# A change to a kernel

A Trainium2 kernel in raw Bass. Each change is traced through the code before it is run; then its result is given, and at the end why.

## The inputs

From the reference program:

~~~python
D_MODEL = 1024
BATCH = 1
SEQ = 128
DEPTH = 1
DEC_BATCH = 1
DEC_SEQ = 1024
PAST_LEN = 256
GRID_W = 64
W_A = 256
W_B = 256
W_C = 512
HEAD_C = 64
H_C = W_C // HEAD_C
D_MIX = W_A + W_B + W_C
CONV_A = 3
CONV_B = 31
LORA_W = 64
LORA_A = 64
N_DIR = 2
OFF_B = 4 * W_A
OFF_C = OFF_B + 3 * W_B
SHIFT_W = 3 * W_C + N_DIR * LORA_W + N_DIR * LORA_A
OFF_G = OFF_C + SHIFT_W
D_IN = OFF_G + W_C
RMS_EPS = 1e-6
LN_EPS = 1e-5
GN_EPS = 64e-5
kernel_name = "hybrid_conv_rwkv7_flow_step"
_drawn_inputs = setup_inputs
def setup_inputs(seed: int = 0) -> dict:
    key = jax.random.key(seed)
    ks = jax.random.split(key, 32)
    nrm = lambda i, shape, s: jax.random.normal(ks[i], shape, jnp.float32) * s
    L = DEPTH
    return {
        'x_prompt': nrm(0, (BATCH, SEQ, D_MODEL), 1.0),
        'x_sample': nrm(1, (DEC_BATCH, DEC_SEQ, D_MODEL), 1.0),
        'c': nrm(2, (DEC_BATCH, D_MODEL), 1.0),
        'state_rwkv': nrm(3, (DEC_BATCH, DEPTH, N_DIR, H_C, HEAD_C, HEAD_C), 0.3),
        'c_ctx': nrm(4, (D_MODEL,), 1.0),
        'ada_w': nrm(5, (L, D_MODEL, 3 * D_MODEL), 0.5 * D_MODEL ** -0.5),
        'ada_b': nrm(6, (L, 3 * D_MODEL), 0.02),
        'g_pre': 1.0 + nrm(7, (L, D_MODEL), 0.05),
        'g_post': 1.0 + nrm(8, (L, D_MODEL), 0.05),
        'w_in': nrm(9, (L, D_MODEL, D_IN), D_MODEL ** -0.5),
        'conv_a': nrm(10, (L, CONV_A, W_A), CONV_A ** -0.5),
        'conv_b': nrm(11, (L, CONV_B, W_B), CONV_B ** -0.5),
        'conv_b_bias': nrm(12, (L, W_B), 0.02),
        'ln_b_g': 1.0 + nrm(13, (L, W_B), 0.05),
        'ln_b_b': nrm(14, (L, W_B), 0.02),
        'mu': jax.random.uniform(ks[15], (L, SHIFT_W), jnp.float32, 0.1, 0.9),
        'w0': jax.random.uniform(ks[16], (L, N_DIR, W_C), jnp.float32, -4.0, 1.0),
        'w2': nrm(17, (L, N_DIR, LORA_W, W_C), 0.1 * LORA_W ** -0.5),
        'a0': nrm(18, (L, N_DIR, W_C), 0.5),
        'a2': nrm(19, (L, N_DIR, LORA_A, W_C), 0.1 * LORA_A ** -0.5),
        'k_k': 0.85 + nrm(20, (L, W_C), 0.05),
        'k_a': 1.0 + nrm(21, (L, W_C), 0.05),
        'r_k': nrm(22, (L, H_C, HEAD_C), 0.1),
        'gn_g': 1.0 + nrm(23, (L, W_C), 0.05),
        'gn_b': nrm(24, (L, W_C), 0.02),
        'w_out': nrm(25, (L, D_MIX, D_MODEL), D_MIX ** -0.5),
    }
def setup_inputs(seed=0):
    import zlib
    import numpy as np
    out = dict(_drawn_inputs(seed))
    spreads = {}
    factors = {'state_rwkv': 7.734,
     'g_post': 3.986,
     'conv_b_bias': 8.0,
     'ln_b_g': 8.0,
     'ln_b_b': 49.869,
     'w2': 4.072,
     'gn_g': 5.306,
     'gn_b': 24.182}
    for name, (base, spread) in spreads.items():
        noise = np.random.default_rng([zlib.crc32(name.encode()), seed]).standard_normal(out[name].shape)
        drawn = base * np.exp(spread * noise) if base else spread * noise
        out[name] = __import__('jax').numpy.asarray(drawn.astype(out[name].dtype))
    for name, factor in factors.items():
        out[name] = (out[name] * factor).astype(out[name].dtype)
    return out
~~~

## The kernel

This version passes the check below. Parts that the changes do not touch are left out, as marked.

~~~python
from contextlib import ExitStack
import concourse.bass as bass
from concourse import mybir
ALU = mybir.AluOpType
ACT = mybir.ActivationFunctionType
F32 = mybir.dt.float32
F32R = mybir.dt.float32r
P = 128
D_MODEL = 1024
KT = D_MODEL // P
SEQ, DEC_SEQ = 128, 1024
GRID_W = 64
ROWS = DEC_SEQ // GRID_W
TP, TS = 2, 132
W = TS + DEC_SEQ + 2
NB = 3
NC = W // NB
D_MIX = 1024
CONV_A, CONV_B = 3, 31
HEAD = 64
C = 64
PAIRS = 4
LEVELS = 6
E_HALF = 0.6065306597126334
RMS_EPS, LN_EPS, GN_EPS, KK_EPS = 1e-6, 1e-5, 64e-5, 1e-12
VEC_ROWS = {}
# ... lines 27 to 33 stand in the diff
N_CB = 2 * CONV_B
N_C = VEC_ROWS["c_ctx"][1] + VEC_ROWS["c"][1]
PIECES = [("gc", 14), ("gc", 15), ("u2", 5), ("u1", 4), ("gb", 6), ("xa", 0), ("cg", 2), ("bg", 1), ("ga", 3),
          ("mix", 7), ("mix", 8), ("mix", 9), ("mix", 10), ("mix", 11), ("mix", 12), ("mix", 13)]
TILES = [kind for kind, _ in PIECES for _ in range(2)]
MIX0 = TILES.index("mix")
MIXES = TILES.count("mix")
RING = 3
PIECE = 2048
N_ADA = KT
GATE_AFTER = 1
GATES = KT // 2
LOADS = [("ada", k) for k in range(KT)]
for _n in range(len(PIECES)):
    LOADS.append(("z", _n))
    if 0 <= _n - GATE_AFTER < GATES:
        LOADS.append(("gate", _n - GATE_AFTER))
HT_BANKS = [(k, TP, P, 0, 0) for k in range(KT)] + \
           [(k, TS + 512 * g, 512, 1 + 4 * g, 1) for g in range(2) for k in range(KT)]
# ... lines 53 to 55 left out
def hybrid_step_kernel(nc, x_prompt, x_sample, c, state_rwkv, c_ctx, ada_w, ada_b, g_pre, g_post, w_in,
                       conv_a, conv_b, conv_b_bias, ln_b_g, ln_b_b, mu, w0, w2, a0, a2, k_k, k_a,
                       r_k, gn_g, gn_b, w_out, y_prompt, y_sample, new_state):
    ctx = ExitStack()
    with ctx:
        def sb(name, *shape):
            return ctx.enter_context(nc.sbuf_tensor(name, [P, *shape], F32))
# ... lines 63 to 69 left out
        def rounded(name, at, *shape):
            return nc.alloc_sbuf_tensor_at(name, [P, *shape], F32R, offset=at)[:, :, :]
        def sem(name):
            return ctx.enter_context(nc.semaphore(name))
        ps = ctx.enter_context(nc.psum_tensor("ps", [P, 8, 512], F32))
        gate_dram = nc.dram_tensor("gate_scratch", [2, D_MODEL], F32, kind="Internal").ap()
        mix_dram = nc.dram_tensor("mix_scratch", [8, P, W], F32, kind="Internal").ap()
        hT = sb("hT", KT, W)
        hT_at = place(hT)
        y = hT[:, 0:4, :]
        q = hT[:, 4:8, :]
        zc = sb("zc", 18, W)
        zc_at = place(zc)
        vT, kT, rT, kkT = (zc[:, 4 * n:4 * n + 4, :] for n in range(4))
        lwT, laT = zc[:, 16, :], zc[:, 17, :]
        zflat = zc[:, :, :].rearrange("p a w -> p (a w)")
        xtok = zflat[:, 0:9 * D_MODEL].rearrange("p (i d) -> p i d", i=9)
        ARENA = 20240
        arena = sb("arena", ARENA)
        arena_at = place(arena)
        vec = sb("vec", N_VEC)
        cb = sb("cb", N_CB)
        cah = sb("cah", 6)
        smod = sb("smod", 16)
        hmu = sb("hmu", 14)
# ... lines 95 to 100 stand in the diff
        eye = sb("eye", P)
        eyes = sb("eyes", C)
        hka = sb("hka", PAIRS)
        oka = sb("oka", PAIRS)
        heads = sb("heads", P)
        tri = sb("tri", 2, 3, C)
        w2s = sb("w2s", 512)
        a2s = sb("a2s", 512)
        def carve(start=0):
            at = [start]
            def take(*shape):
                n = 1
                for s in shape:
                    n *= s
                v = arena[:, at[0]:at[0] + n]
                at[0] += n
                assert at[0] <= ARENA, at[0]
# ... lines 118 to 123 left out
        def cols(name):
            return vec[:, VEC_ROWS[name][0]:VEC_ROWS[name][0] + VEC_ROWS[name][1]]
        def col(name, i):
            return cols(name)[:, i:i + 1]
# ... lines 128 to 130 left out
        ring = take(RING, PIECE)
        take(2, PIECE)
        lo2 = take(4, W)
        raw = take(2, W)
        nsum = take(W)
        ones = take(P)
        back = take(4, P)
        kn = take(W)
        w_rest = rounded("weights_rest", arena_at, RING, PIECE)
        w_round = rounded("weights_rounded", arena_at + 4 * RING * PIECE, 2, PIECE)
        lo2_r = rounded("input_rest_2", arena_at + 4 * (RING + 2) * PIECE, 4, W)
        kk_r = rounded("input_rest_1", zc_at + 4 * 12 * W, 4, W)
        hi_of_h = rounded("input_rounded", hT_at, KT, W)
        lo_full = [kkT[:, k, :] if k < 4 else lo2[:, k - 4, :] for k in range(KT)]
        lo_of_h = [kk_r[:, k, :] if k < 4 else lo2_r[:, k - 4, :] for k in range(KT)]
        T = zc[:, 0:8, :]
# ... lines 147 to 155 stand in the diff
        part1 = ExitStack()
        def sem1(name):
            s = part1.enter_context(nc.semaphore(name))
            sems1.append(s.num)
            return s
        sems1 = []
# ... lines 162 to 168 stand in the diff
        s_wo1 = sem1("weights_rest_ready")
# ... lines 170 to 177 stand in the diff
        s_c = sem1("modulation_landed")
        s_ct = sem1("modulation_transposed")
        s_vt = sem1("vectors_transposed")
# ... lines 181 to 188 stand in the diff
        s_sd = sem1("x_deviation_ready")
        s_xn = sem1("x_normalised")
        s_xt = sem1("x_transposed")
        s_ha = sem1("hT_written_by_act")
        s_z = sem1("tile_projected")
        s_th = sem1("tanh_ready")
        s_glu = sem1("glu_ready")
        s_gb = sem1("gate_b_ready")
        s_xa = sem1("xa_copied")
        s_cx = sem1("cg_times_xa_ready")
        s_bg = sem1("bg_applied")
        s_ya = sem1("ya_ready")
        s_raw = sem1("raw_copied")
        s_sum = sem1("neighbours_summed")
        s_mix = sem1("shift_mixed")
# ... lines 204 to 223 left out
        def dest(m):
            return zc[:, m + 8 if m < 4 else m if m < 8 else m - 8 if m < 12 else m + 4, :]
        def zbanks(j):
            return ps[:, NB * (j % 2):NB * (j % 2) + NB, 0:NC]
        def as3(a):
            return a.rearrange("p (n w) -> p n w", n=NB)
        def read_by(j):
            i = j - TILES.index(TILES[j])
            if TILES[j] == "u2":
                i += TILES.count("gc")
            return {"u2": s_th, "u1": s_glu, "gb": s_gb, "xa": s_xa, "cg": s_cx, "bg": s_bg, "ga": s_ya,
                    "mix": s_raw, "gc": s_gc}[TILES[j]], i + 1
        with nc.Block() as block:
            @block.sync
            def _(sp):
                def flat(a):
                    names = "abcd"[:len(a.shape)]
                    return a if len(names) == 1 else a.rearrange(f"{' '.join(names)} -> ({' '.join(names)})")
                def load_ada(k):
# ... lines 243 to 249 stand in the diff
                    if name == "c":
                        for k in range(RING):
                            load_ada(k)
                sp.dma_start(vb[0:N_CB, :], conv_b.rearrange("a j (h p) -> (a j h) p", p=P)).then_inc(s_vec, 16)
                def spill(first, tiles, ready, count, spilled):
                    sp.wait_ge(ready, count)
                    sp.dma_start(mix_dram[first:first + 2].rearrange("m p w -> p m w"), tiles).then_inc(spilled, 16)
                for n, (kind, k) in enumerate(LOADS):
                    if n >= RING:
                        before, m = LOADS[n - RING]
                        used, per = {"ada": (s_wu, 1), "gate": (s_gu, 1), "z": (s_z, 2)}[before]
                        sp.wait_ge(used, per * (m + 1))
                    slot = ring[:, n % RING, :]
                    if kind == "ada":
                        if k >= RING:
                            load_ada(k)
                    elif kind == "gate":
                        sp.dma_start(slot.rearrange("p (k n) -> p k n", k=2),
                                     ada_w[0, 2 * k * P:2 * (k + 1) * P, 2048:3072].rearrange("(k p) n -> p k n", p=P)).then_inc(s_wl[n % RING], 16)
                    else:
# ... lines 270 to 283 stand in the diff
                        spill(6, T[:, 6:8, :], s_gc, 4, s_sg)
                    if (kind, k) == ("z", MIX0 // 2 + RING):
# ... lines 286 to 292 stand in the diff
            @block.gpsimd
            def _(pool):
                n_pool = [0]
                def link(ins):
                    n_pool[0] += 1
                    ins.then_inc(s_pool, 1)
                    pool.wait_ge(s_pool, n_pool[0])
                link(pool.memset(blocks, 1.0))
                for l in range(7):
                    b = 1 << l
                    m = blocks[:, l, :].rearrange("p (n b) -> p n b", b=b)
                    link(pool.affine_select(out=m, in_=m, compare_op=ALU.is_ge, fill=0.0, base=0,
                                            pattern=[[-b, P // b], [0, b]], channel_multiplier=1))
                    link(pool.affine_select(out=m, in_=m, compare_op=ALU.is_ge, fill=0.0, base=b - 1,
                                            pattern=[[b, P // b], [0, b]], channel_multiplier=-1))
                    if l == 0:
                        pool.tensor_copy(eye[:, :], blocks[:, 0, :]).then_inc(s_const, 1)
                link(pool.tensor_copy(heads[:, :], blocks[:, 6, :]))
                for half in range(2):
                    r = slice(64 * half, 64 * half + 64)
                    link(pool.tensor_copy(eyes[r, :], blocks[r, 0, r]))
                    link(pool.tensor_tensor(lvl[r, :, :], blocks[r, 1:7, r], blocks[r, 0:6, r], ALU.subtract))
                pool.memset(ones[:, :], 1.0 / 256)
                link(pool.memset(triw, 1.0))
                for n, (sign, base) in enumerate(((1, -1), (1, 0), (-1, -1), (-1, 0))):
                    link(pool.affine_select(out=triw[:, n, :], in_=triw[:, n, :], compare_op=ALU.is_ge, fill=0.0,
                                            base=base, pattern=[[sign, P]], channel_multiplier=-sign))
                for d in range(2):
                    for half in range(2):
                        r = slice(64 * half, 64 * half + 64)
                        for slot, kind in enumerate((0, 1, 0)):
                            link(pool.tensor_copy(tri[r, d, slot, :], triw[r, 2 * d + kind, r]))
                for n, e in enumerate((RMS_EPS, LN_EPS, KK_EPS, GN_EPS)):
                    pool.memset(epst[:, n:n + 1], e)
                link(pool.memset(back, 0.0))
                link(pool.affine_select(out=back, in_=back, compare_op=ALU.not_equal, fill=1.0, base=0,
                                        pattern=[[-32, 4], [-16, 2], [0, HEAD]], channel_multiplier=1))
                link(pool.memset(kn[:, 0:16], 0.0))
                for a in (0, TS - 2, W - 2):
                    for v, n in ((hi_of_h, KT), (kk_r, 4), (lo2_r, 4)):
                        last = pool.tensor_copy(v[:, :, a:a + 2], kn[:, 0:2 * n].rearrange("p (k c) -> p k c", c=2))
                last.then_inc(s_const, 1)
                def split_rest(p):
                    slot = ring[:, LOADS.index(("z", p)) % RING, :]
                    pool.wait_ge(s_wh, p + 1)
                    pool.tensor_tensor(w_rest[:, LOADS.index(("z", p)) % RING, :], slot,
                                       w_round[:, p % 2, :].bitcast(F32), ALU.subtract).then_inc(s_wo1, 1)
                for n, (k, at, w, _, s) in enumerate(HT_BANKS):
                    if n == KT + 2:
# ... lines 342 to 345 left out
                    pool.tensor_tensor(lo_of_h[k][:, at:at + w], lo_full[k][:, at:at + w], hi_of_h[:, k, at:at + w].bitcast(F32),
                                       ALU.subtract).then_inc(s_hs[0], 1)
                for j in range(len(TILES)):
# ... lines 349 to 351 left out
                    if m >= 0:
# ... lines 353 to 355 left out
                        pool.tensor_tensor(nsum[:, 1:W - 1], raw[:, m % 2, 0:W - 2], raw[:, m % 2, 2:W], ALU.add).then_inc(s_sum, 1)
            @block.scalar
            def _(act):
# ... lines 359 to 375 left out
                def round_weights(p):
                    n = LOADS.index(("z", p))
                    act.wait_ge(s_wl[n % RING], 16 * (n // RING + 1))
                    if p >= 2:
                        act.wait_ge(s_z, 2 * (p - 1))
                    act.activation(w_round[:, p % 2, :], ring[:, n % RING, :], ACT.Copy).then_inc(s_wh, 1)
                for n in range(len(HT_BANKS)):
                    if n == KT:
                        round_weights(0)
                    k, at, w, _, s = HT_BANKS[n]
                    act.wait_ge(s_xt, n + 1)
                    act.activation(hi_of_h[:, k, at:at + w], ps[:, n % 8, 0:w], ACT.Identity,
                                   bias=shf[:, k, s:s + 1], scale=scl[:, k, s:s + 1]).then_inc(s_ha, 1)
                def kk_norm(a):
# ... lines 390 to 393 left out
                    act.activation(zc[:, 17, :], kT[:, a, :], ACT.Square, scale=col("k_k", a)).then_inc(s_kq, 1)
# ... lines 395 to 438 left out
                    if h and (j + 3) // 2 < len(PIECES):
                        round_weights((j + 3) // 2)
                    if j == MIX0 - 1:
                        layer_norm()
                    if MIX0 + 5 <= j <= MIX0 + 8:
                        kk_norm(j - MIX0 - 5)
                    if j == MIX0 + 13:
                        act.wait_ge(s_mix, 13)
                        act.activation(lwT, lwT, ACT.Tanh).then_inc(s_lwt, 1)
            @block.tensor
            def _(pe):
                pe.wait_ge(s_const, 1)
                pe.wait_ge(s_c, 32)
                pe.transpose(ps[:, 5, 0:N_C], va[0:N_C, :], eye[0:N_C, 0:N_C]).then_inc(s_ct, 1)
                pe.wait_ge(s_smod, 1)
# ... lines 454 to 470 stand in the diff
                        pe.wait_ge(s_sc, 1)
                    if n >= 8:
                        pe.wait_ge(s_hf, n - 7)
                    for i in range(w // P):
                        last = pe.transpose(ps[:, n % 8, P * i:P * i + P], xtok[:, i0 + i, P * k:P * k + P], eye[:, :])
                    last.then_inc(s_xt, 1)
                def layer_norm(step):
                    if step < NB:
                        n = step
                        cut = slice(n * NC, (n + 1) * NC)
                        if n == 0:
                            pe.wait_ge(s_cv, 2)
                        else:
                            pe.wait_ge(s_lx, n)
                        pe.matmul(ps[:, 6, 0:NC], ones[:, :], T[:, 4, cut], start=True, stop=False)
# ... lines 486 to 494 left out
                def kk_norm(a):
                    pe.wait_ge(s_kq, a + 1)
                    for n in range(NB):
# ... lines 498 to 501 left out
                        pe.matmul(ps[32 * a:32 * a + 32, 6 + n % 2, 0:NC], heads[:, 48:80], zc[:, 17, n * NC:(n + 1) * NC],
# ... lines 503 to 505 left out
                for j in range(len(TILES)):
                    p = j // 2
                    cut = slice(P * (j % 2), P * (j % 2) + P)
                    w_hi = w_round[:, p % 2, :].rearrange("p (k n) -> p k n", k=KT)
                    w_lo = w_rest[:, LOADS.index(("z", p)) % RING, :].rearrange("p (k n) -> p k n", k=KT)
# ... lines 511 to 515 left out
                    for b in range(NB):
                        o, cols_b = ps[:, NB * (j % 2) + b, 0:NC], slice(NC * b, NC * (b + 1))
                        if j == 0 and b < 2:
                            pe.wait_ge(s_hf, (2 * KT + 1, len(HT_BANKS))[b])
                            for by in range(2):
                                pe.wait_ge(s_hs[by], rests(by, (2 * KT, len(HT_BANKS))[b]))
                        for k in range(KT):
                            pe.matmul(o, w_hi[:, k, cut], hi_of_h[:, k, cols_b], start=(k == 0), stop=False)
                            pe.matmul(o, w_hi[:, k, cut], lo_of_h[k][:, cols_b], start=False, stop=False)
                            last = pe.matmul(o, w_lo[:, k, cut], hi_of_h[:, k, cols_b], start=False, stop=(k == KT - 1))
                        if b == NB - 1:
                            last.then_inc(s_z, 1)
                        if j == MIX0 or (j == MIX0 + 1 and b == 0):
                            layer_norm(NB * (j - MIX0) + b)
                        if MIX0 + 6 <= j <= MIX0 + 9 and b == 0:
                            kk_norm(j - MIX0 - 6)
                    g = p - GATE_AFTER
                    if j % 2 and 0 <= g < GATES:
# ... lines 534 to 543 stand in the diff
                    for n in range(NB):
                        at = NB * a + n
                        if at >= 2:
                            pe.wait_ge(s_kn, at - 1)
                        pe.matmul(ps[:, 6 + at % 2, 0:NC], back[:, a, :], kn[:, n * NC:(n + 1) * NC],
                                  start=True, stop=True).then_inc(s_kp, 1)
            @block.vector
            def _(dve):
                n_dve = [0]
                def link(ins):
                    n_dve[0] += 1
                    ins.then_inc(s_dve, 1)
                    dve.wait_ge(s_dve, n_dve[0])
                dve.wait_ge(s_ct, 1)
                dve.tensor_copy(vec[:, 0:N_C], ps[:, 5, 0:N_C]).then_inc(s_vc, 1)
                dve.wait_ge(s_vc, 1)
                dve.wait_ge(s_tm, 1)
                link(dve.scalar_tensor_tensor(out=smod[:, :], in0=small[:, 18:34], scalar=1.0, in1=vec[:, 0:16],
                                              op0=ALU.add, op1=ALU.mult))
                dve.tensor_scalar(smod[:, :], smod[:, :], 0.5, None, ALU.mult).then_inc(s_smod, 1)
                dve.wait_ge(s_ss, 9)
                dve.tensor_scalar(ss, ss, 1.0 / D_MODEL, RMS_EPS, ALU.mult, ALU.add).then_inc(s_ms, 1)
                dve.wait_ge(s_sd, 1)
                link(dve.reciprocal(rs, ss))
                for i in range(9):
                    dve.tensor_scalar(xtok[:, i, :], xtok[:, i, :], rs[:, i:i + 1], None, ALU.mult).then_inc(s_xn, 1)
                dve.wait_ge(s_vt, 1)
                dve.tensor_copy(vec[:, N_C:], ps[:, 6, N_C:N_VEC]).then_inc(s_vc, 1)
                dve.wait_ge(s_vt, 2)
                dve.tensor_scalar(cb[:, :], ps[:, 7, 0:N_CB], 0.5, None, ALU.mult)
                dve.wait_ge(s_vc, 2)
                dve.tensor_scalar(cah[:, :], cols("conv_a"), 0.5, None, ALU.mult)
                dve.tensor_scalar(hmu[:, :], cols("mu"), 0.5, None, ALU.mult)
                dve.tensor_scalar(hka[:, :], cols("k_a"), 0.5, None, ALU.mult)
# ... lines 578 to 589 stand in the diff
                for n in range(len(HT_BANKS)):
                    k, at, w, _, s = HT_BANKS[n]
                    dve.wait_ge(s_ha, n + 1)
                    dve.tensor_scalar(lo_full[k][:, at:at + w], ps[:, n % 8, 0:w], scl[:, k, s:s + 1], shf[:, k, s:s + 1],
                                      ALU.mult, ALU.add).then_inc(s_hf, 1)
                    if REST_BY[n] == 1:
                        dve.wait_ge(s_hf, n + 1)
                        dve.tensor_tensor(lo_of_h[k][:, at:at + w], lo_full[k][:, at:at + w], hi_of_h[:, k, at:at + w].bitcast(F32),
                                          ALU.subtract).then_inc(s_hs[1], 1)
                U1 = TILES.index("u1")
                taps_after = dict(zip(range(U1, MIX0), (5, 6, 6, 6, 7, 7, 3, 3, 6, 6, 4, 3)))
                assert sum(taps_after.values()) == 2 * CONV_B
                taps_done = [0]
                def conv_some(n):
                    for _ in range(n):
                        g, tap = divmod(taps_done[0], CONV_B)
# ... lines 606 to 610 left out
                def conv_taps(g, first, last):
                    x, o = T[:, 2 + g, :], T[:, 4 + g, :]
                    order = [CONV_B // 2] + [t for t in range(CONV_B) if t != CONV_B // 2]
                    for t in order[first:last]:
                        w = cb[:, 2 * t + g:2 * t + g + 1]
                        off = t - CONV_B // 2
                        if off == 0:
                            link(dve.tensor_scalar(o, x, w, col("conv_b_bias", g), ALU.mult, ALU.add))
                            continue
                        for at, n, step in ((TP, SEQ, 1), (TS, ROWS, GRID_W)):
# ... lines 621 to 623 left out
                            a, b = at + lo * step, at + hi * step
                            done = dve.scalar_tensor_tensor(out=o[:, a:b], in0=x[:, a + off * step:b + off * step], scalar=w,
                                                            in1=o[:, a:b], op0=ALU.mult, op1=ALU.add)
                        if t == order[-1]:
                            done.then_inc(s_cv, 1)
                        else:
                            link(done)
                def conv_a_half(g):
                    x, o = xa[:, g, :], ya[:, g, :]
                    link(dve.tensor_scalar(o, x, cah[:, 2 + g:3 + g], None, ALU.mult))
                    xg, og = (a[:, TS:TS + DEC_SEQ].rearrange("p (r w) -> p r w", w=GRID_W) for a in (x, o))
                    for t, off in ((0, -1), (2, 1)):
                        w = cah[:, 2 * t + g:2 * t + g + 1]
                        dve.scalar_tensor_tensor(out=o[:, TP:TP + SEQ], in0=x[:, TP + off:TP + SEQ + off], scalar=w,
                                                 in1=o[:, TP:TP + SEQ], op0=ALU.mult, op1=ALU.add)
                        lo, hi = max(0, -off), GRID_W - max(0, off)
                        link(dve.scalar_tensor_tensor(out=og[:, :, lo:hi], in0=xg[:, :, lo + off:hi + off], scalar=w,
                                                      in1=og[:, :, lo:hi], op0=ALU.mult, op1=ALU.add))
                def layer_norm():
                    for n in range(NB):
                        cut = slice(n * NC, (n + 1) * NC)
                        dve.wait_ge(s_lm, n + 1)
                        dve.tensor_tensor(T[:, 0:2, cut], T[:, 4:6, cut],
                                          ps[:, 6, 0:NC].unsqueeze(1).to_broadcast([P, 2, NC]), ALU.subtract).then_inc(s_lx, 1)
                        dve.wait_ge(s_ls, n + 1)
                        link(dve.reciprocal(raw[:, 0, cut], raw[:, 0, cut]))
                        link(dve.tensor_tensor(T[:, 0:2, cut], T[:, 0:2, cut],
                                               raw[:, 0, cut].unsqueeze(1).to_broadcast([P, 2, NC]), ALU.mult))
                    for g in range(2):
                        dve.tensor_scalar(T[:, g, :], T[:, g, :], col("ln_b_g", g), col("ln_b_b", g),
                                          ALU.mult, ALU.add).then_inc(s_lr, 1)
                    for g in range(2):
                        dve.wait_ge(s_lt, g + 1)
                        link(dve.scalar_tensor_tensor(out=T[:, 2 + g, :], in0=T[:, 2 + g, :], scalar=1.0, in1=T[:, g, :],
                                                      op0=ALU.add, op1=ALU.mult))
                        dve.scalar_tensor_tensor(out=T[:, 6 + g, :], in0=T[:, 2 + g, :], scalar=0.25, in1=T[:, 6 + g, :],
                                                 op0=ALU.mult, op1=ALU.mult).then_inc(s_yb, 1)
                def kk_ready():
                    for at in range(NB * PAIRS):
                        a, cut = at // NB, slice(at % NB * NC, at % NB * NC + NC)
                        dve.wait_ge(s_kp, at + 1)
                        dve.scalar_tensor_tensor(out=kkT[:, a, cut], in0=kT[:, a, cut], scalar=col("k_k", a),
                                                 in1=ps[:, 6 + at % 2, 0:NC], op0=ALU.mult, op1=ALU.mult).then_inc(s_kn, 1)
                for j, kind in enumerate(TILES):
                    h, z = j % 2, zbanks(j)
# ... lines 669 to 676 stand in the diff
                        dve.wait_ge(s_th, 5 + h)
                        dve.scalar_tensor_tensor(out=as3(T[:, 2 + h, :]), in0=as3(T[:, h, :]), scalar=1.0, in1=z,
                                                 op0=ALU.add, op1=ALU.mult).then_inc(s_glu, 1)
                    elif kind == "gb":
                        dve.wait_ge(s_th, 7 + h)
                        dve.scalar_tensor_tensor(out=as3(T[:, 6 + h, :]), in0=as3(T[:, 6 + h, :]), scalar=1.0, in1=z,
                                                 op0=ALU.add, op1=ALU.mult).then_inc(s_gb, 1)
                    elif kind == "cg":
# ... lines 685 to 691 stand in the diff
                    elif kind == "ga":
                        dve.wait_ge(s_th, 9 + h)
                        link(dve.scalar_tensor_tensor(out=as3(xa[:, 2 + h, :]), in0=as3(xa[:, 2 + h, :]), scalar=1.0, in1=z,
                                                      op0=ALU.add, op1=ALU.mult))
                        dve.wait_ge(s_bg, h + 1)
                        dve.tensor_tensor(ya[:, h, :], ya[:, h, :], xa[:, 2 + h, :], ALU.mult).then_inc(s_ya, 1)
                    elif kind == "mix":
                        if i == MIXES - 1:
                            kk_ready()
                        dve.wait_ge(s_sum, i + 1)
                        o = dest(i)[:, 1:W - 1]
                        dve.scalar_tensor_tensor(out=o, in0=nsum[:, 1:W - 1], scalar=hmu[:, i:i + 1], in1=o,
                                                 op0=ALU.mult, op1=ALU.add).then_inc(s_mix, 1)
                        if i == 11:
                            dve.wait_ge(s_kd, NB * PAIRS)
                            dve.reciprocal(kn, kn).then_inc(s_kr, 1)
                    elif kind == "gc":
                        dve.wait_ge(s_th, i + 1)
                        dve.scalar_tensor_tensor(out=as3(T[:, 4 + i, :]), in0=as3(T[:, 4 + i, :]), scalar=1.0, in1=z,
                                                 op0=ALU.add, op1=ALU.mult).then_inc(s_gc, 1)
# ... lines 712 to 795 left out
        S = [take(2, PAIRS, C) for _ in range(2)]
# ... lines 797 to 801 left out
        def first(n, d):
            return STARTS[n][d] not in [at for pair in STARTS[:n] for at in pair]
# ... lines 804 to 816 left out
        with nc.Block() as block:
            @block.sync
            def _(sp):
                for d in DIRS:
                    for g, r in enumerate(HALVES):
                        sp.dma_start(sio[r, d], state_in[d, g]).then_inc(q_sl, 16)
                sp.wait_ge(q_fc, 1)
                for d in DIRS:
                    for g, r in enumerate(HALVES):
                        sp.dma_start(state_out[d, g], sio[r, d]).then_inc(q_ns, 16)
                sp.wait_ge(q_ns, 64)
            @block.tensor
            def _(pe):
# ... lines 830 to 895 left out
                def outputs_begin(n):
                    state = S[min(n // PC, 1)]
                    earlier(pe, q_ye, 2 * n)
                    for d, a in BLOCKS_OF:
                        for r in HALVES:
                            pe.matmul(bank(3)[r, d, a, :], state[r, d, a, :], QK[n % 2][r, d, a, 1, :],
                                      start=((d, a) == (0, 0)), stop=False, skip_group_check=True)
                    for d, a in BLOCKS_OF:
                        for r in HALVES:
                            last = pe.matmul(bank(3)[r, d, a, :], VT[n % 2][r, d, a, :], KA[n % 2][r, d, a, 1, :],
                                             start=False, stop=False, skip_group_check=True)
# ... lines 907 to 914 left out
                def outputs_end(n):
                    pe.wait_ge(q_uc, n + 1)
                    for d, a in BLOCKS_OF:
                        for r in HALVES:
                            last = pe.matmul(bank(3)[r, d, a, :], UT[r, d, a, :], TA[n % 2][r, d, a, 1, :],
                                             start=False, stop=((d, a) == (1, PAIRS - 1)), skip_group_check=True)
# ... lines 921 to 1089 left out
            def _(pool):
                for v in (ls, S[0], keep):
                    last = pool.memset(v, 1.0 if v is keep else 0.0)
                for at in (0, TP + SEQ, W - 2):
                    pool.memset(hT[:, :, at:at + 2], 0.0)
# ... lines 1095 to 1098 left out
                def mask_level(n, l):
# ... lines 1100 to 1107 left out
                    pool.tensor_tensor(flat(Um[l % 3]), TA[n % 2][:, :, :, 0, :].rearrange("p d a c -> p (d a) c"),
                                       lvl[:, l, :].unsqueeze(1).to_broadcast([P, 2 * PAIRS, C]), ALU.mult).then_inc(q_um, 1)
# ... lines 1110 to 1113 left out
                def bonus_keys(n):
                    for d in DIRS:
                        pool.wait_ge(q_kd, 2 * n + d + 1)
                        if first(n, d):
                            pool.tensor_tensor(chunk(q, n, d), kd[:, d], chunk(rT, n, d), ALU.mult).then_inc(q_bt, 1)
                        else:
                            pool.tensor_tensor(bt, kd[:, d], chunk(rT, n, d), ALU.mult).then_inc(q_bt, 1)
                            pool.wait_ge(q_bt, 2 * n + d + 1)
                            pool.tensor_tensor(chunk(q, n, d), chunk(q, n, d), bt, ALU.add).then_inc(q_bonus, 1)
# ... lines 1123 to 1135 left out
            def _(dve):
                def wide(name):
                    return cols(name).rearrange("p (d a) -> p d a", d=2).unsqueeze(3).to_broadcast([P, 2, PAIRS, C])
                def by_direction(b):
                    return ps[:, b, :].rearrange("p (a d c) -> p d a c", a=PAIRS, d=2)
                def add_bias(n, which):
                    dve.wait_ge(q_lora, 2 * n + which + 1)
                    dve.tensor_tensor((xw, av)[which], by_direction(4 + which), wide(("w0", "a0")[which]),
                                      ALU.add).then_inc((q_xw, q_xa)[which], 1)
                def sum_decays(n):
                    dve.wait_ge(q_p1, n + 1)
                    earlier(dve, q_dend, 2 * n)
                    dve.tensor_tensor_scan(LA.rearrange("p d a c -> p (d a c)"), keep,
                                           xw.rearrange("p d a c -> p (d a c)"), 0.0, ALU.mult, ALU.add).then_inc(q_cum, 1)
                def split_decays(n):
                    dve.wait_ge(q_cum, n + 1)
                    dve.tensor_tensor(LB[:, 0], LA[:, 0], xw[:, 0], ALU.subtract)
                    dve.tensor_tensor(LB[:, 1], LA[:, 1, :, C - 1:C].to_broadcast([P, PAIRS, C]), LA[:, 1], ALU.subtract).then_inc(q_half, 1)
                    dve.wait_ge(q_half, n + 1)
                    dve.tensor_tensor(LA[:, 1], LB[:, 1], xw[:, 1], ALU.add).then_inc(q_log, 1)
# ... lines 1156 to 1159 left out
                def queries(n):
                    dve.wait_ge(q_exp, 3 * (n + 1))
                    earlier(dve, q_y12, n - 1)
                    for d in DIRS:
                        dve.tensor_tensor(QK[n % 2][:, d, :, 0, :], chunk(kkT, n, d), eB[:, d], ALU.mult).then_inc(q_q, 1)
                        dve.tensor_tensor(QK[n % 2][:, d, :, 1, :], chunk(rT, n, d), eA[:, d], ALU.mult).then_inc(q_q, 1)
# ... lines 1166 to 1170 left out
                def mask(n, slot, product_of, to, done):
                    earlier(dve, (q_y3, q_y12)[slot], n - 1)
                    for d in DIRS:
                        dve.wait_ge(product_of, 2 * n + d + 1)
                        dve.tensor_tensor(to[n % 2][:, d].rearrange("p a s c -> p a (s c)"),
                                          ps[:, 4 + 2 * slot + d, :].rearrange("p (a k) -> p a k", a=PAIRS),
                                          tri[:, d, 0:2, :].rearrange("p s c -> p (s c)").unsqueeze(1).to_broadcast([P, PAIRS, P]),
                                          ALU.mult).then_inc(done, 1)
                def eye8():
                    return eyes[:, :].unsqueeze(1).to_broadcast([P, 2 * PAIRS, C])
# ... lines 1181 to 1193 left out
                def add_state(n):
# ... lines 1195 to 1197 left out
                    dve.tensor_tensor(flat(state), flat(state), flat(bank(2)), ALU.add).then_inc(q_sa, 1)
                def decay_state(n):
# ... lines 1200 to 1202 left out
                    dve.tensor_tensor(flat(state), flat(state),
                                      dend[:, n % 2].rearrange("p d a -> p (d a)").unsqueeze(2).to_broadcast([P, 2 * PAIRS, C]),
                                      ALU.mult).then_inc(q_st, 1)
                def add_outputs(n):
                    dve.wait_ge(q_y3, n + 1)
                    for d in DIRS:
# ... lines 1209 to 1211 left out
                        else:
                            dve.tensor_tensor(yc, yc, bank(3)[:, d], ALU.add).then_inc(q_ye, 1)
# ... lines 1214 to 1264 left out
        take(8 * D_MODEL - 2 * W)
# ... lines 1266 to 1270 left out
        xr = take(XO, D_MODEL)
        gout = take(2, D_MODEL)
        gg = take(2, D_MODEL)
        yab = kkT
        wo = zflat[:, 4 * W:4 * W + 8 * D_MODEL].rearrange("p (k n) -> p k n", k=8)
        wo_hi = rounded("w_out_rounded", zc_at + 4 * 16 * W, 8, D_MODEL)
        wo_lo = rounded("w_out_rest", zc_at + 4 * 4 * W, 8, D_MODEL)
# ... lines 1278 to 1282 left out
        WO_ORDER = (2, 3, 0, 1)
# ... lines 1284 to 1331 left out
        with nc.Block() as block:
            @block.sync
            def _(sp):
                def store(i):
                    sp.wait_ge(s_or, i + 1)
                    sp.dma_start(y_prompt[0] if i == 0 else y_sample[0, P * (i - 1):P * i, :],
                                 xr[:, i % XO, :]).then_inc(s_st2[i % XO], 16)
                def load_gate(b):
                    cut = CUTS[b]
                    sp.dma_start(gt[:, :, cut], mix_dram[4:8, :, cut].rearrange("m p w -> p m w")).then_inc(s_gl[b], 16)
                for c in range(WO_PARTS):
                    at = 2 * P * WO_ORDER[c]
                    sp.dma_start(wo[:, wo_part(c), :],
                                 w_out[0, at:at + 2 * P, :].rearrange("(k p) n -> p k n", p=P)).then_inc(s_wo[c], 16)
                load_gate(0)
                sp.dma_start(yab, mix_dram[0:4].rearrange("m p w -> p m w")).then_inc(s_ab, 16)
                load_gate(1)
                load_gate(2)
                sp.dma_start(gg, gate_dram[:, :].unsqueeze(0).to_broadcast([P, 2, D_MODEL])).then_inc(s_gg, 16)
                for i in range(9):
                    if i >= XO:
                        sp.wait_ge(s_st2[i % XO], 16 * (i // XO))
                    sp.dma_start(xr[:, i % XO, :], x_prompt[0] if i == 0 else x_sample[0, P * (i - 1):P * i, :]).then_inc(s_xr[i % XO], 16)
# ... lines 1355 to 1358 left out
                for i in range(XO):
                    sp.wait_ge(s_st2[i], 16 * 3)
            @block.tensor
            def _(pe):
# ... lines 1363 to 1400 left out
                def output(i):
                    pe.wait_ge(f_yl, needs[i])
                    at = first_col[i]
                    if i >= 2:
                        pe.wait_ge(s_og, i - 1)
                    for n in range(8):
# ... lines 1407 to 1413 left out
                        hi, rest = (v[:, k % 4, at:at + P] for v in (hi, rest))
# ... lines 1415 to 1433 left out
            def _(act):
# ... lines 1435 to 1443 left out
                def affine(n):
                    a, cut = BLOCKS[n]
                    act.wait_ge(f_n, n + 1)
                    act.activation(y[:, a, cut], y[:, a, cut], ACT.Identity, bias=col("gn_b", a), scale=col("gn_g", a)).then_inc(f_af, 1)
                def mean_square(i):
# ... lines 1449 to 1455 left out
                    act.activation(ss2[:, i:i + 1], ss2[:, i:i + 1], ACT.Sqrt, bias=epst[:, 0:1], scale=1.0 / D_MODEL).then_inc(s_os, 1)
# ... lines 1457 to 1499 left out
            def _(pool):
# ... lines 1501 to 1505 left out
                for n, (a, cut) in enumerate(BLOCKS):
                    pool.wait_ge(f_af, n + 1)
                    pool.wait_ge(f_bd, n + 1)
                    pool.tensor_tensor(y[:, a, cut], y[:, a, cut], vT[:, a, cut], ALU.add).then_inc(f_bo, 1)
# ... lines 1510 to 1514 left out
            def _(dve):
                def centre(n):
                    a, cut = BLOCKS[n]
                    dve.wait_ge(f_pm, n + 1)
                    dve.scalar_tensor_tensor(out=y[:, a, cut], in0=ps[:, 4, 0:width(cut)], scalar=-1.0 / HEAD, in1=y[:, a, cut],
                                             op0=ALU.mult, op1=ALU.add).then_inc(f_xc, 1)
# ... lines 1521 to 1536 left out
                def finish(i):
# ... lines 1538 to 1546 left out
                    dve.tensor_tensor(xr[:, slot, :], xr[:, slot, :], gout[:, i % 2, :], ALU.add).then_inc(s_or, 1)
# ... lines 1548 to 1575 left out
_INS = ["x_prompt", "x_sample", "c", "state_rwkv", "c_ctx", "ada_w", "ada_b", "g_pre", "g_post", "w_in",
        "conv_a", "conv_b", "conv_b_bias", "ln_b_g", "ln_b_b", "mu", "w0", "w2", "a0", "a2", "k_k", "k_a",
        "r_k", "gn_g", "gn_b", "w_out"]
_OUTS = [(1, SEQ, D_MODEL), (1, DEC_SEQ, D_MODEL), (1, 1, 2, 8, 64, 64)]
# ... lines 1580 to 1595 left out
~~~

## The check

Each version is built for the chip and then run in the instruction-level simulator with its race detector on. The run must end, and the outputs must be finite and agree with the reference within bounds. A version can fail by a data race, a semaphore race, a deadlock, NaN or inf, wrong values, a read of memory that it has not written, or a refusal by the build. The simulator fills memory that was never written with NaN and refuses most reads of bytes that still belong to an earlier tile. The race detector takes semaphore waits and drains, with what follows from them, as order. Queue order serves between TensorE's matmuls and transposes, except in the row-tile case below; on another engine it does not order a compute instruction's write after an earlier compute instruction's read, whatever the distance. It also counts as data races, when nothing orders them, two engines on one PSUM bank and 32-partition quadrant, reads included; two matmuls from different row tiles of one tiling mode into one bank and quadrant; and two Pool instructions in which different Q7 cores both read or both write the same 16 partitions, the cores being counted from each operand's start partition. A wait on an engine's compute instruction covers its earlier compute instructions. Most reads of SBUF or PSUM bytes last written under another tensor's name are refused, padding included.

## Change 1, to the kernel above

~~~diff
--- before.py
+++ after.py
@@ -27,7 +27,7 @@
 _n = 0
 for _name, _rows in (("c_ctx", 8), ("c", 8), ("g_pre", 8), ("conv_b_bias", 2), ("ln_b_g", 2), ("ln_b_b", 2),
                      ("mu", 14), ("w0", 8), ("a0", 8), ("k_k", 4), ("k_a", 4), ("r_k", 4), ("gn_g", 4),
-                     ("gn_b", 4), ("conv_a", 6)):
+                     ("gn_b", 4), ("conv_a", 6), ("ada_b", 24), ("g_post", 8)):
     VEC_ROWS[_name] = (_n, _rows)
     _n += _rows
 N_VEC = _n
@@ -95,6 +95,8 @@
         omu = sb("omu", 14)
         shf = sb("shf", KT, 2)
         scl = sb("scl", KT, 2)
+        modc = sb("modc", 2 * KT, 2)
+        gcol = sb("gcol", KT, 2)
         small = sb("small", 36)
         epst = sb("epst", 4)
         lvl = sb("lvl", LEVELS, C)
@@ -147,9 +149,6 @@
         xa, ya = rT, zc[:, 16:18, :]
         va, vb = raw[:, 0, 0:P], raw[:, 0, P:2 * P]
         junk = kn[:, 16:16 + D_MODEL]
-        spare = rT.rearrange("p a w -> p (a w)")
-        row, adab = spare[0:2, 0:2048], spare[0:2, 2048:4096]
-        grow, gpost = zc[0:2, 16, 0:D_MODEL], zc[0:2, 17, 0:D_MODEL]
         blocks = raw[:, 1, 0:7 * P].rearrange("p (l j) -> p l j", l=7)
         triw = nsum[:, 0:4 * P].rearrange("p (l j) -> p l j", l=4)
         ss, rs = small[:, 0:9], small[:, 9:18]
@@ -162,7 +161,6 @@
         s_vec = sem1("vectors_landed")
         s_w2 = sem1("lora_landed")
         s_x = [sem1(f"x_landed_{i}") for i in range(3)]
-        s_adab = sem1("ada_b_landed")
         s_wl = [sem1(f"weights_landed_{i}") for i in range(RING)]
         s_wu = sem1("weights_used")
         s_wh = sem1("weights_rounded")
@@ -170,8 +168,8 @@
         s_hf = sem1("hT_copied_full")
         s_hs = [sem1("hT_rest_by_pool"), sem1("hT_rest_by_dve")]
         s_gu = sem1("gate_weights_used")
-        s_gr = sem1("gate_row_ready")
-        s_gst = sem1("gate_row_stored")
+        s_gr = sem1("gate_columns_ready")
+        s_gst = sem1("gate_stored")
         s_const = sem1("constants_built")
         s_pool = sem1("pool_chain")
         s_dve = sem1("dve_chain")
@@ -181,8 +179,6 @@
         s_vc = sem1("vectors_copied")
         s_tm = sem1("tanh_of_modulation")
         s_smod = sem1("silu_of_modulation")
-        s_row = sem1("ada_rows_copied")
-        s_at = sem1("ada_transposed")
         s_sc = sem1("scale_shift_ready")
         s_ss = sem1("squares_summed")
         s_ms = sem1("mean_square_ready")
@@ -243,7 +239,7 @@
                     sp.dma_start(ring[:, k % RING, :], ada_w[0, k * P:(k + 1) * P, 0:2048]).then_inc(s_wl[k % RING], 16)
                 given = {"c_ctx": c_ctx, "c": c, "g_pre": g_pre, "conv_b_bias": conv_b_bias, "ln_b_g": ln_b_g,
                          "ln_b_b": ln_b_b, "mu": mu, "w0": w0, "a0": a0, "k_k": k_k, "k_a": k_a, "r_k": r_k,
-                         "gn_g": gn_g, "gn_b": gn_b, "conv_a": conv_a}
+                         "gn_g": gn_g, "gn_b": gn_b, "conv_a": conv_a, "ada_b": ada_b, "g_post": g_post}
                 for name, (r0, n) in VEC_ROWS.items():
                     sp.dma_start(va[r0:r0 + n, :], flat(given[name]).rearrange("(r p) -> r p", p=P)).then_inc(
                         s_c if name in ("c_ctx", "c") else s_vec, 16)
@@ -270,14 +266,11 @@
                         at = 256 * PIECES[k][1]
                         sp.dma_start(slot.rearrange("p (k n) -> p k n", k=KT),
                                      w_in[0, :, at:at + 256].rearrange("(k p) n -> p k n", p=P)).then_inc(s_wl[n % RING], 16)
-                    if n == 0:
-                        for s in range(2):
-                            sp.dma_start(adab[s:s + 1, :], ada_b[:, 0:2048]).then_inc(s_adab, 16)
-                            sp.dma_start(grow[s:s + 1, :], ada_b[:, 2048:3072]).then_inc(s_adab, 16)
-                            sp.dma_start(gpost[s:s + 1, :], g_post).then_inc(s_adab, 16)
                     if (kind, k) == ("z", GATE_AFTER + GATES + 2):
                         sp.wait_ge(s_gr, 1)
-                        sp.dma_start(gate_dram, grow).then_inc(s_gst, 16)
+                        for s in range(2):
+                            sp.dma_start(gate_dram[s].rearrange("(m p) -> p m", p=P), gcol[:, :, s],
+                                         allow_slow_non_contiguous=True).then_inc(s_gst, 16)
                     if (kind, k) == ("z", 4):
                         spill(4, T[:, 4:6, :], s_gc, 2, s_sg)
                     if (kind, k) == ("z", 5):
@@ -286,7 +279,7 @@
                         spill(0, ya, s_ya, 2, s_sa)
                     if (kind, k) == ("z", MIX0 // 2 + RING + 1):
                         spill(2, T[:, 6:8, :], s_yb, 2, s_sb)
-                sp.wait_ge(s_gst, 16)
+                sp.wait_ge(s_gst, 32)
                 sp.wait_ge(s_sg, 32)
                 sp.wait_ge(s_sa, 16)
                 sp.wait_ge(s_sb, 16)
@@ -454,17 +447,13 @@
                 mods = smod[:, :].rearrange("p (s k) -> p k s", k=KT)
                 for k in range(KT):
                     pe.wait_ge(s_wl[k % RING], 16 * (k // RING + 1))
-                    for b in range(4):
-                        last = pe.matmul(ps[0:2, b, :], mods[:, k, :], ring[:, k % RING, 512 * b:512 * b + 512],
-                                         start=(k == 0), stop=(k == KT - 1))
+                    for m in range(2 * KT):
+                        last = pe.matmul(ps[:, 4, 2 * m:2 * m + 2], ring[:, k % RING, P * m:P * m + P], mods[:, k, :],
+                                         start=(k == 0 and m == 0), stop=(k == KT - 1), skip_group_check=True)
                     last.then_inc(s_wu, 1)
                 pe.wait_ge(s_vec, 16 * (len(VEC_ROWS) - 1))
                 pe.transpose(ps[:, 6, 0:N_VEC], va[0:N_VEC, :], eye[0:N_VEC, 0:N_VEC]).then_inc(s_vt, 1)
                 pe.transpose(ps[:, 7, 0:N_CB], vb[0:N_CB, :], eye[0:N_CB, 0:N_CB]).then_inc(s_vt, 1)
-                pe.wait_ge(s_row, 1)
-                for m in range(16):
-                    last = pe.transpose(ps[:, 4, 2 * m:2 * m + 2], row[:, P * m:P * m + P], eye[0:2, 0:2])
-                last.then_inc(s_at, 1)
                 pe.wait_ge(s_xn, 9)
                 for n, (k, at, w, i0, _) in enumerate(HT_BANKS):
                     if n == 4:
@@ -534,10 +523,10 @@
                         n = LOADS.index(("gate", g))
                         pe.wait_ge(s_wl[n % RING], 16 * (n // RING + 1))
                         for k in (2 * g, 2 * g + 1):
-                            for b in range(2):
-                                at = D_MODEL * (k % 2) + 512 * b
-                                last = pe.matmul(ps[0:2, 6 + b, :], mods[:, k, :], ring[:, n % RING, at:at + 512],
-                                                 start=(k == 0), stop=(k == KT - 1))
+                            for m in range(KT):
+                                at = D_MODEL * (k % 2) + P * m
+                                last = pe.matmul(ps[:, 6, 2 * m:2 * m + 2], ring[:, n % RING, at:at + P], mods[:, k, :],
+                                                 start=(k == 0 and m == 0), stop=(k == KT - 1), skip_group_check=True)
                         last.then_inc(s_gu, 1)
                 pe.wait_ge(s_kr, 1)
                 for a in range(PAIRS):
@@ -578,12 +567,11 @@
                 dve.tensor_scalar(oka[:, :], cols("k_a"), -0.5, 1.0, ALU.mult, ALU.add)
                 dve.tensor_scalar(omu[:, :], cols("mu"), -1.0, 1.0, ALU.mult, ALU.add)
                 dve.wait_ge(s_wu, KT)
-                dve.wait_ge(s_adab, 96)
-                dve.tensor_tensor(row, ps[0:2, 0:4, :].rearrange("p b n -> p (b n)"), adab, ALU.add).then_inc(s_row, 1)
-                dve.wait_ge(s_at, 1)
-                cols4 = ps[:, 4, 0:32].rearrange("p (m s) -> p m s", s=2)
-                dve.tensor_copy(shf[:, :, :], cols4[:, 0:KT, :])
-                dve.scalar_tensor_tensor(out=scl[:, :, :], in0=cols4[:, KT:, :], scalar=1.0,
+                ada_bias = cols("ada_b").unsqueeze(2).to_broadcast([P, 3 * KT, 2])
+                link(dve.tensor_tensor(modc[:, :, :], ps[:, 4, 0:4 * KT].rearrange("p (m s) -> p m s", s=2),
+                                       ada_bias[:, 0:2 * KT, :], ALU.add))
+                dve.tensor_copy(shf[:, :, :], modc[:, 0:KT, :])
+                dve.scalar_tensor_tensor(out=scl[:, :, :], in0=modc[:, KT:, :], scalar=1.0,
                                          in1=cols("g_pre").unsqueeze(2).to_broadcast([P, KT, 2]),
                                          op0=ALU.add, op1=ALU.mult).then_inc(s_sc, 1)
                 dve.wait_ge(s_sc, 1)
@@ -669,8 +657,10 @@
                     i = j - TILES.index(kind)
                     if j == 2 * (GATE_AFTER + GATES):
                         dve.wait_ge(s_gu, GATES)
-                        link(dve.tensor_tensor(grow, ps[0:2, 6:8, :].rearrange("p b n -> p (b n)"), grow, ALU.add))
-                        dve.tensor_tensor(grow, grow, gpost, ALU.mult).then_inc(s_gr, 1)
+                        link(dve.tensor_tensor(gcol[:, :, :], ps[:, 6, 0:2 * KT].rearrange("p (m s) -> p m s", s=2),
+                                               ada_bias[:, 2 * KT:, :], ALU.add))
+                        dve.tensor_tensor(gcol[:, :, :], gcol[:, :, :],
+                                          cols("g_post").unsqueeze(2).to_broadcast([P, KT, 2]), ALU.mult).then_inc(s_gr, 1)
                     if kind in ("u1", "gb", "cg", "bg", "ga", "gc"):
                         dve.wait_ge(s_z, j + 1)
                     if kind == "u1":
@@ -685,7 +675,7 @@
                         dve.wait_ge(s_xa, h + 1)
                         dve.tensor_tensor(as3(xa[:, h, :]), as3(xa[:, h, :]), z, ALU.mult).then_inc(s_cx, 1)
                         dve.wait_ge(s_cx, h + 1)
-                        dve.wait_ge(s_gst, 16)
+                        dve.wait_ge(s_gst, 32)
                         conv_a_half(h)
                     elif kind == "bg":
                         dve.tensor_tensor(as3(ya[:, h, :]), as3(ya[:, h, :]), z, ALU.mult).then_inc(s_bg, 1)
~~~

### Trace

1. Hunks in order.
 - `VEC_ROWS` gains `ada_b` (24 rows) and `g_post` (8 rows).
 - New SBUF tensors `modc` [P,16,2] and `gcol` [P,8,2].
 - The views `row`, `adab`, `grow`, `gpost` on `rT` and `zc[16:18]` go.
 - `s_adab`, `s_row`, `s_at` go; two semaphores get new labels.
 - `given` gains two entries.
 - SP drops the bias loads and stores the gate by two DMAs on `s_gst`; two waits become 32.
 - PE computes ada products as columns in bank 4 and gate products as columns in bank 6.
 - DVE adds the bias into `modc`, fills `shf` and `scl`, and later builds `gcol`.

2. Row table. Running starts: c_ctx 0, c 8, g_pre 16, conv_b_bias 24, ln_b_g 26, ln_b_b 28, mu 30, w0 44, a0 52, k_k 60, k_a 64, r_k 68, gn_g 72, gn_b 76, conv_a 80, ada_b 86, g_post 110. `N_VEC` = 118, within the 128 rows of `va` and the 128 columns of `eye`. `va[0:118]` is covered without a gap. The rearrangement of `ada_b` (1,3072) gives 24 rows of 128; `g_post` gives 8.

3. Vector semaphore count. 17 names, two on `s_c`, leave 15 DMAs on `s_vec`, plus `vb`: 16 × 16 = 256. PE waits `16 * (len(VEC_ROWS) - 1)` = 256. It is the full total, so no partial sum can satisfy it. `s_c` still totals 32.

4. Space, in floats per partition: hT 9264, zc 20844, arena 20240, vec 118, cb 62, cah 6, smod 16, hmu 14, omu 14, shf 16, scl 16, modc 32, gcol 16, small 36, epst 4, lvl 384, eye 128, eyes 64, hka and oka 8, heads 128, tri 384, w2s and a2s 1024. The sum is 52818, or 211272 bytes. The Trainium skill's SBUF page puts the usable space at about 208 KiB, 212992 bytes. The margin is about 1,500 bytes and growth is 320. Modest rounding of small tensors fits; nothing printed adds another tensor.

5. Ada matmuls. k=0, m=0: stationary `ring[:, 0, 0:128]`, moving `mods[:, 0, :]` [128,2], output `ps[:, 4, 0:2]` on 128 partitions, with start. Does starting only at m=0 leave stale bits for m=1? The Trainium skill's PSUM page says the first flagged matmul clears the bits over the whole 2 KiB bank in the written quadrants, and an unflagged one overwrites where the bit is clear. All four quadrants are written, so m=1..15 at k=0 overwrite, and k=1..7 add. A start occurs here once, at k=0, m=0. Last trip k=7, m=15 writes columns 30:32 and stops. Operands are fp32 in SBUF, output in one bank.

6. Ring handling. Each k waits `s_wl[k % RING]` for `16 * (k // RING + 1)`; k=7 uses slot 1 at 48. `last.then_inc(s_wu, 1)` is on m=15, and MATMULs complete in program order, so reloads stay guarded.

7. Removed PE waits on `s_row`. What did they protect? Banks 0 to 3 were read by DVE as rows; the new code puts no ada data there, so HT transposes n=0..3 meet no printed earlier reader. Bank 4 at n=4: `pe.wait_ge(s_sc, 1)` precedes it, and DVE reads bank 4 in a linked add before the `s_sc` instruction. Bank 5: its read increments `s_vc`, which precedes `s_smod`, which PE awaited. Banks 6 and 7 (n=6, 7) are read by DVE before `s_sc`. While DVE reads bank 4, PE can be in banks 0-3, 6 or 7 only. Those are other banks.

8. Does ACT read `scl` too soon at n=0, now that PE no longer passes through `s_row`? `s_xt` ≥ 1 did not imply `s_sc` before either, since `scl` was written after `s_at`. The needed wait can only stand among ACT's omitted lines, which this diff leaves unchanged.

9. DVE modulation. `ada_bias` reads `vec` columns 86:110, written under `s_vc` and awaited by `dve.wait_ge(s_vc, 2)`. Shapes: PSUM [P,16,2] plus broadcast [P,16,2]; one PSUM input. `link` completes `modc` before the copy and the `scl` operation read it. m 0..7 is shift, 8..15 scale, matching columns 0:1024 and 1024:2048. The (m, s) order matches `shf[:, k, s]`. `shf`'s unlinked copy precedes the `s_sc` instruction, whose wait covers it.

10. Gate matmuls occur after j=3, 5, 7, 9 (g=0..3). First: k=0, m=0 starts in `ps[:, 6, 0:2]`; g=1 uses k=2, 3; last k=7, m=7 at columns 14:16. `at` = 1024·(k%2)+128m stays below 2048. Could the HT use of bank 6 (n=22) overlap? PE at j=0, b=1 waits `s_hf` for 24, after both the ACT and DVE reads. In between, z tiles use banks 0-5. Bank 6 is next written by `layer_norm` at j=18, behind `s_cv` 2, whose last tap follows DVE's read at j=10.

11. `gcol`. At j=10 DVE waits `s_gu` 4, adds `ada_bias[:, 16:24, :]` through `link`, then multiplies by `g_post` in place and signals `s_gr`. The same-engine chain is closed by the link. SBUF and PSUM shapes are all [P,8,2].

12. Store. `gate_dram[s]` as (m p) → p m is [128,8] with steps 1 and 128; the source `gcol[:, :, s]` has step 2. It is element-wise, 1024 descriptors of 4 bytes, 64 per engine over 16 engines, far under 65,535. Element m·128+p receives column m of partition p, the order that `gg` reads. The two DMAs touch separate rows. The keyword `allow_slow_non_contiguous=True` has no other printed use; whether the builder accepts it is not shown.

13. Waits on `s_gst`: 2 × 16 = 32, the total, both at `cg` and at the end of SP. Can SP and DVE block each other? SP stores after issuing z7, load 19, whose slot wait is gate3's `s_gu` 4. `s_gr` comes at DVE j=10, before the wait at j=12. PE reaches tile 9 with loads through 17 only. No cycle forms. `gate_dram` is read in a later block, after SP's wait.

14. Freed regions. `xa` and `ya` lost their early contents. Does any reader need them? `conv_a_half` writes all of `o` first with `tensor_scalar`, and ACT fills `xa` under `s_xa`. `kkT`, where rest data sits, was not part of `spare`. The `s_gst` wait before `conv_a_half` is now merely spare.

15. Weighing. Counts, banks, indices and order all close. The riskiest new access is the shared-bank column accumulation in banks 4 and 6; `start=(k == 0 and m == 0)` with full 128-partition outputs closes it, and `pe.wait_ge(s_sc, 1)` closes the removed row wait. The residual doubt is the builder's acceptance of the store and the tight space. The forecast is that the version passes.

Verdict before the run: it passes the check (chance of passing: 88 in 100).

### Result

The version passed the check. It also gave the right result on a Trainium2 chip.

## Why change 1 passed

A near version failed with a data race:

~~~text
PsumBankConflict: PSUM bank conflict (core 0): DVE READ(ps) and the earlier PE WRITE(ps) both use PSUM bank 0, partitions 0-31, and nothing orders them: the earlier instruction is PE instruction #132 and engine DVE is only synchronized with PE instructions through #131.
Prior Instruction I-755 :  PE Matmult wait:S[x_normalised]>=9 out=[dt.float32@ps_set:[[4096, 128], [1, 128]]] in=[dt.float32@eye_set:[[128, 128], [1, 128]], dt.float32@zc_set:[[20844, 128], [1, 128]]] start_tensor_calc=True stop_tensor_calc=True is_transpose=True tile_size=(128, 128) tile_position=(0, 0)  update:S[x_transposed]++1
[cut]
~~~

From that version to this one:

~~~diff
--- before.py
+++ after.py
@@ -449,5 +449,5 @@
                     pe.wait_ge(s_wl[k % RING], 16 * (k // RING + 1))
                     for m in range(2 * KT):
-                        last = pe.matmul(ps[:, 0, 2 * m:2 * m + 2], ring[:, k % RING, P * m:P * m + P], mods[:, k, :],
+                        last = pe.matmul(ps[:, 4, 2 * m:2 * m + 2], ring[:, k % RING, P * m:P * m + P], mods[:, k, :],
                                          start=(k == 0 and m == 0), stop=(k == KT - 1), skip_group_check=True)
                     last.then_inc(s_wu, 1)
@@ -569,5 +569,5 @@
                 dve.wait_ge(s_wu, KT)
                 ada_bias = cols("ada_b").unsqueeze(2).to_broadcast([P, 3 * KT, 2])
-                link(dve.tensor_tensor(modc[:, :, :], ps[:, 0, 0:4 * KT].rearrange("p (m s) -> p m s", s=2),
+                link(dve.tensor_tensor(modc[:, :, :], ps[:, 4, 0:4 * KT].rearrange("p (m s) -> p m s", s=2),
                                        ada_bias[:, 0:2 * KT, :], ALU.add))
                 dve.tensor_copy(shf[:, :, :], modc[:, 0:KT, :])
~~~

The likeliest break was the PSUM bank holding the modulation columns. The change removes `pe.wait_ge(s_row, 1)` and the row transposes, so after the two vector transposes PE waits only for `s_xn` 9. DVE raises that count before it adds the bias into `modc`. PE may therefore transpose x for n = 0 to 3 into banks 0 to 3 while DVE reads the columns. They sit in `ps[:, 4, ...]`, and PE's first write to bank 4 (n = 4) follows `pe.wait_ge(s_sc, 1)`, which DVE signals after its linked add.

The near version differs only in using bank 0. Its message names a DVE read and PE #132, an x transpose waiting `x_normalised` 9. One transpose, 8·16 = 128 matmuls and two vector transposes make 131, the point through which DVE is synchronized, so #132 is the n = 0 transpose into bank 0. The DVE read is the `modc` add: it is the only printed DVE read of bank 0 that does not first wait, through `s_ha`, for an x transpose. The deciding rule is in the message and the Trainium skill's PSUM page: two engines on one bank and quadrant need an order. Within bank 4, `start=(k == 0 and m == 0)` clears the bits once and keeps every column's sum.

The trace in hindsight. The forecast was right. Step 7 decided it: bank 4 is guarded by the `s_sc` wait, while banks 0 to 3 are open to PE during the DVE read. Steps 5 and 10 closed the accumulation and gate reuse. The recount confirms 118 rows, 256 on `s_vec`, 211272 bytes, load 19 for z7 and 32 on `s_gst`. One clause of step 7 is false, without effect on the forecast: during the bank 4 read PE cannot be in banks 6 or 7, because DVE has already waited `s_vt` 2 for the vector transposes there, and n = 6 and 7 come after the `s_sc` wait. Step 8 rested on omitted ACT lines for the first read of `scl`. Step 12 left the builder's acceptance of `allow_slow_non_contiguous=True` open, and step 4 the rounding of space; the pass settles all three for this build, and the right result on the chip agrees. The near version on a chip: not run.

To carry over. When a change removes a cross-engine round trip that also delayed later PSUM writes, list which banks the writer can now reach before the reader's next signal, and check that the bank being read is first rewritten behind a wait on that reader.
